# A change to a kernel

A Trainium2 kernel in raw Bass. Each change is traced through the code before it is run; then its result is given, and at the end why.

## The inputs

From the reference program:

~~~python
D_MODEL = 1024
BATCH = 1
SEQ = 512
DEPTH = 1
GRID_W = 64
CTX_LEN = 256
SSD_HEADS = 8
SSD_HEAD_DIM = 64
SSD_INNER = SSD_HEADS * SSD_HEAD_DIM
SSD_STATE = 64
SSD_GROUPS = 2
SSD_CONV = 5
SSD_XBC = SSD_INNER + 2 * SSD_GROUPS * SSD_STATE
SSD_COLS = SSD_INNER + SSD_XBC + 2 * SSD_HEADS
HG_HEADS = 4
HG_DK = 128
HG_DV = 128
HG_INNER = HG_HEADS * HG_DV
HG_COLS = 5 * HG_INNER
D_MIX = SSD_INNER + HG_INNER
IN_COLS = SSD_COLS + HG_COLS
CHUNK = 64
N_EXPERTS = 32
TOP_K = 4
D_FF = D_MODEL
SWIGLU_ALPHA = 1.702
SWIGLU_LIMIT = 7.0
MOE_BLOCK = 128
EPS = 1e-6
kernel_name = 'hybrid_ssd_hgrn2_moe_diffusion_block'
_drawn_inputs = setup_inputs
def setup_inputs(seed: int = 0) -> dict:
    key = jax.random.key(seed)
    ks = jax.random.split(key, 26)
    f32 = jnp.float32
    nrm = lambda k, shape, s: jax.random.normal(k, shape, f32) * s
    dt0 = jnp.exp(jax.random.uniform(ks[10], (DEPTH, 2, SSD_HEADS), f32, math.log(1e-3), math.log(1e-1)))
    return {
        'x': nrm(ks[0], (BATCH, SEQ, D_MODEL), 1.0),
        'c': nrm(ks[1], (BATCH, D_MODEL), 1.0),
        'ctx': nrm(ks[2], (BATCH, CTX_LEN, D_MODEL), 1.0),
        'c_ctx': nrm(ks[3], (D_MODEL,), 1.0),
        'ada_w': nrm(ks[4], (DEPTH, D_MODEL, 6 * D_MODEL), 0.5 * D_MODEL ** -0.5),
        'ada_b': nrm(ks[5], (DEPTH, 6 * D_MODEL), 0.02),
        'mix_pre_norm': 1.0 + nrm(ks[6], (DEPTH, D_MODEL), 0.02),
        'mix_post_norm': 1.0 + nrm(ks[7], (DEPTH, D_MODEL), 0.02),
        'w_in': nrm(ks[8], (DEPTH, D_MODEL, IN_COLS), D_MODEL ** -0.5),
        'w_out': nrm(ks[9], (DEPTH, D_MIX, D_MODEL), D_MIX ** -0.5),
        'ssd_conv_w': nrm(ks[11], (DEPTH, SSD_CONV, SSD_XBC), SSD_CONV ** -0.5),
        'ssd_conv_b': nrm(ks[12], (DEPTH, SSD_XBC), 0.02),
        'ssd_dt_bias': dt0 + jnp.log(-jnp.expm1(-dt0)),
        'ssd_a_log': jnp.log(jax.random.uniform(ks[13], (DEPTH, 2, SSD_HEADS), f32, 1.0, 16.0)),
        'ssd_d': 1.0 + nrm(ks[14], (DEPTH, SSD_HEADS), 0.1),
        'ssd_norm': 1.0 + nrm(ks[15], (DEPTH, SSD_INNER), 0.02),
        'hg_lb': 1.0 + nrm(ks[16], (DEPTH + 1, 2, HG_INNER), 0.1),
        'hg_norm': 1.0 + nrm(ks[17], (DEPTH, HG_INNER), 0.02),
        'ffn_pre_norm': 1.0 + nrm(ks[18], (DEPTH, D_MODEL), 0.02),
        'ffn_post_norm': 1.0 + nrm(ks[19], (DEPTH, D_MODEL), 0.02),
        'router_w': nrm(ks[20], (DEPTH, D_MODEL, N_EXPERTS), D_MODEL ** -0.5),
        'router_b': nrm(ks[21], (DEPTH, N_EXPERTS), 0.01),
        'moe_w1': nrm(ks[22], (DEPTH, N_EXPERTS, D_MODEL, 2 * D_FF), D_MODEL ** -0.5),
        'moe_b1': nrm(ks[23], (DEPTH, N_EXPERTS, 2 * D_FF), 0.02),
        'moe_w2': nrm(ks[24], (DEPTH, N_EXPERTS, D_FF, D_MODEL), D_FF ** -0.5),
        'moe_b2': nrm(ks[25], (DEPTH, N_EXPERTS, D_MODEL), 0.02),
    }
def setup_inputs(seed=0):
    import zlib
    import numpy as np
    out = dict(_drawn_inputs(seed))
    spreads = {}
    factors = {'ctx': 5.511,
     'c_ctx': 6.275,
     'mix_pre_norm': 2.938,
     'mix_post_norm': 3.113,
     'ssd_conv_b': 3.393,
     'ssd_norm': 4.904,
     'hg_lb': 8.0,
     'hg_norm': 5.884,
     'ffn_post_norm': 25.707,
     'router_b': 4.283,
     'moe_b1': 8.0,
     'moe_b2': 8.0,
     'ssd_d': 2.751}
    for name, (base, spread) in spreads.items():
        noise = np.random.default_rng([zlib.crc32(name.encode()), seed]).standard_normal(out[name].shape)
        drawn = base * np.exp(spread * noise) if base else spread * noise
        out[name] = __import__('jax').numpy.asarray(drawn.astype(out[name].dtype))
    for name, factor in factors.items():
        out[name] = (out[name] * factor).astype(out[name].dtype)
    return out
~~~

## The kernel

This version passes the check below. Parts that the changes do not touch are left out, as marked.

~~~python
from contextlib import ExitStack
import numpy as np
import concourse.bass as bass
from concourse import mybir
F32 = mybir.dt.float32
BF16 = mybir.dt.bfloat16
U32 = mybir.dt.uint32
ALU = mybir.AluOpType
ACT = mybir.ActivationFunctionType
AX = mybir.AxisListType.X
P = 128
D = 1024
KD = D // P
SEQ, CTX = 512, 256
GRID_W = 64
ROWS = SEQ // GRID_W
NL, NCX = SEQ // P, CTX // P
# ... lines 18 to 22 left out
HH, HD = 4, 128
HIN = HH * HD
NE, TOPK, DFF = 32, 4, 1024
ALPHA, LIMIT = 1.702, 7.0
EPS = 1e-6
# ... lines 28 to 37 left out
COL = dict(z=(0, SIN), xs=(SIN, SIN), bcd=(2 * SIN, XBC - SIN + 2 * SH),
           q=(SSD_COLS, HIN), ff=(SSD_COLS + HIN, HIN), fb=(SSD_COLS + 2 * HIN, HIN),
           v=(SSD_COLS + 3 * HIN, HIN), g=(SSD_COLS + 4 * HIN, HIN))
# ... lines 41 to 47 stand in the diff
HEAD = [("q", h) for h in range(HH)] + [("ff", 0), ("fb", 0)]
FILL = {(c, L): u for c, us in enumerate((
# ... lines 50 to 59 stand in the diff
TAIL = [("ada", j) for j in range(4, 12)]
# ... lines 61 to 71 stand in the diff
    CC[_n] = slice(_o, _o + _w)
    _o += _w
NCC = _o
RR, _o = {}, 0
for _n, _w in (("lbraw", 2048), ("snorm", 512), ("hnorm", 512), ("dtb", 16), ("alog", 16), ("dsk", 8), ("rb", 32),
# ... lines 77 to 91 left out
    m.append(np.eye(P, dtype=bool))
# ... lines 93 to 124 left out
def program(nc, x, ctx_in, cols, rows, w_ada, w_in, w_out, w_rt, w1, w2, bb, cf_in, cu_in, rc_in, out):
    with ExitStack() as es:
        sems = {}
        def sem(n):
            if n not in sems:
                sems[n] = es.enter_context(nc.semaphore(n))
            return sems[n]
        def sb(n, shape, dt=F32):
            return es.enter_context(nc.sbuf_tensor(n, shape, dt))
        cf = sb("cf", [P, NCF])
        cu = sb("cu", [P, 7, P], U32)
        ident, le, ge, gt, lt, ones, iota = [cf[:, i * P:(i + 1) * P] for i in range(7)]
        colv = sb("colv", [P, NCC])
        rowv = sb("rowv", [P, NSM])
        row = {n: rowv[:, RR[n] - RR["snorm"]:RR[n] - RR["snorm"] + w] for n, w in
               (("snorm", 512), ("hnorm", 512), ("dtb", 16), ("alog", 16), ("dsk", 8), ("rb", 32))}
        sc = sb("sc", [P, KD, 32])
        mcol = sb("mcol", [P, 16, 2])
        mf = sb("mf", [P, 16])
        arow = sb("arow", [P, 512])
# ... lines 145 to 150 stand in the diff
        eal = sb("eal", [P, 16])
        ARENA = 48152
        arena = sb("arena", [P, ARENA])
# ... lines 154 to 167 left out
        W = {r: at(o, 4096, "p (k n) -> p k n", k=KD) for r, o in (("A", W0), ("B", W0 + 4096), ("C", S0))}
# ... lines 169 to 173 left out
        qT = at(QV0, 2048, "p (h t) -> p h t", h=HH)
# ... lines 175 to 189 left out
        osb = la[:, 0]
        zz = at(LA0 + 2048, 2048, "p (c n) -> p c n", c=NL)
        gg = at(K0, 2048, "p (c n) -> p c n", c=NL)
# ... lines 193 to 198 left out
        ys = at(T0 + 3584, 1024, "p (b n) -> p b n", b=2)
        yt = at(T0 + 5120, 512)
        junk2 = at(T0 + 4608, 1024)
        mixT = at(QV0, 4096, "p (k t) -> p k t", k=KD)
# ... lines 203 to 258 left out
        cnt_u = sb("cnt_u", [1, 2], U32)
        eid = sb("eid", [1, NCOL], U32)
        ixH, ixL = [sb(n, [P, 2], U32) for n in ("ixH", "ixL")]
        spH, spL = [sb(n, [P, 1], U32) for n in ("spH", "spL")]
        ones3 = sb("ones3", [35, P], BF16)
        pall = es.enter_context(nc.psum_tensor("pall", [P, 8, 512], F32))
        ps = [pall[:, b, :] for b in range(8)]
# ... lines 266 to 271 left out
        def perm(ap, c=None):
            v = ap.rearrange("p (r g) -> p g r", g=GRID_W)
            n = GRID_W // NL
            return v if c is None else v[:, c * n:(c + 1) * n, :]
        def heads(ap, w=64):
            return ap.unsqueeze(2).to_broadcast([ap.shape[0], ap.shape[1], w])
        def chained(eng):
            n = {}
            def done(ins, s):
                ins.then_inc(sem(s), 1)
                n[s] = n.get(s, 0) + 1
# ... lines 283 to 289 stand in the diff
            return kk[:, d, c - 1 + 2 * d]
        block = es.enter_context(nc.Block())
        @block.sync
        def _(sp):
            nc.sync.dma_start(cf[:], cf_in).then_inc(sem("consts_in"), 16)
            nc.sync.dma_start(colv[:], cols).then_inc(sem("consts_in"), 16)
            def load_x(b):
                src = ctx_in if b == 0 else x[(b - 1) * 2 * P:b * 2 * P, :]
                nc.sync.dma_start(xt[:, 2 * b:2 * b + 2, :], src.rearrange("(b p) n -> p b n", p=P)).then_inc(sem(f"x_in{b}"), 16)
            def load(i):
                name, j = LOADS[i]
                for p in BEFORE[name, j] if i >= 4 else ():
                    sp.wait_ge(sem("unit_done"), LAST[p] + 1)
                if name == "ada":
                    b, l = j // 4, j % 4
                    src = w_ada[256 * l:256 * l + 256, 2048 * b:2048 * b + 2048]
                    to = adaw[:, l] if b == 0 else Wk[ROOM[name, j]]
                elif name == "out":
                    src = w_out[:, j * 512:(j + 1) * 512]
                    to = W[ROOM[name, j]]
                else:
                    src = w_in[:, COL[name][0]:COL[name][0] + COL[name][1]]
                    to = W[ROOM[name, j]][:, :, 0:src.shape[1]]
                nc.sync.dma_start(to, src.rearrange("(k p) n -> p k n", p=P)).then_inc(sem(f"ada_in{i}" if i < 4 else f"w_in{ROOM[name, j]}"), 16)
                if LOADS[i - 2] in (("ada", 7), ("ada", 11)):
                    b = LOADS[i - 2][1] // 4 - 1
                    sp.wait_ge(sem("unit_read"), NU[LOADS[i - 2]] + 1)
                    for g in range(4):
                        nc.sync.dma_start(ada_d[4 * b + g:4 * b + g + 1, :], arow[32 * g:32 * g + 1, :]).then_inc(sem("ada_out"), 16)
# ... lines 319 to 337 left out
            sp.wait_ge(sem("mix_read"), 2 * NL)
            sp.wait_ge(sem("ada_out"), 16 * len(TAIL))
# ... lines 340 to 349 left out
            def load_slot(s, e):
                if s < 16:
                    h, k = s % 8 // 4, s % 4
                    src = w1[e, k * 256:(k + 1) * 256, h * 1024:(h + 1) * 1024]
                else:
                    src = w2[e, (s - 16) * 256:(s - 15) * 256, :]
                nc.sync.dma_start(wr[s], src.rearrange("a (k p) n -> p (a k) n", p=P)).then_inc(sem(f"slot_in{s}"), 16)
# ... lines 357 to 361 left out
            sp.wait_ge(sem("unit_done"), NU["z", NL - 1] + 1)
# ... lines 363 to 369 left out
            for c in range(NL):
# ... lines 371 to 374 left out
                if c == 1:
                    sp.wait_ge(sem("unit_done"), len(UNITS))
# ... lines 377 to 423 left out
        def _(pe):
            mm = nc.tensor.matmul
            tp = nc.tensor.transpose
            def unit(u):
                name, j = u
                i = AT[group(u)]
                if i < 4:
# ... lines 431 to 441 stand in the diff
                            last = mm(b[32 * g:32 * g + 32, :], sc[:, 2 * l + k, :], w[:, k, g * 512:(g + 1) * 512],
                                      start=2 * l + k == 0, stop=2 * l + k == KD - 1)
                    last.then_inc(sem("unit_done"), 1)
# ... lines 445 to 451 stand in the diff
                            lhs = hT[:, k, t * P:(t + 1) * P] if t < NCX else hN[:, k, (t - NCX) * P:(t - NCX + 1) * P]
# ... lines 453 to 456 left out
                for k in range(KD):
                    if u == ("q", 0):
                        pe.wait_ge(sem("h_mod"), k + 1)
                    if name in ("ff", "fb", "v", "g"):
# ... lines 461 to 467 left out
                    elif name in ("xl", "bl", "cl"):
                        a = dict(x=j * P, b=0, c=P)[name[0]]
                        o, lhs, rhs = b, w[:, k, a:a + P], hN[:, k, :]
                    elif name in ("xc", "bc"):
                        a = dict(x=j * P, b=0)[name[0]]
                        o, lhs, rhs = b[:, 0:CTX], w[:, k, a:a + P], hT[:, k, 0:CTX]
                    else:
                        o, lhs, rhs = b, mixT[:, k, j * P:(j + 1) * P], w[:, k, :]
                    last = mm(o, lhs, rhs, start=k == 0, stop=k == KD - 1)
                last.then_inc(sem("unit_done"), 1)
            def ada_turn():
                pe.wait_ge(sem("unit_read"), 4)
# ... lines 480 to 503 left out
            def sums(c):
# ... lines 505 to 507 left out
                for d in range(2):
                    for h in range(HH):
                        sl = slice(h * HD, (h + 1) * HD)
# ... lines 511 to 513 left out
            for c in range(NL):
# ... lines 515 to 521 left out
                for L in range(8):
# ... lines 523 to 537 left out
                    if L == 3:
                        pe.wait_ge(sem("unit_read"), NU["v", c] + 1)
                        pe.wait_ge(sem("hkw"), HSUM[c + 1])
                        for d in HDIRS[c]:
                            for h in range(HH):
                                sl = slice(h * HD, (h + 1) * HD)
# ... lines 544 to 550 left out
                for h in range(HH):
                    sl = slice(h * HD, (h + 1) * HD)
# ... lines 553 to 556 left out
            back = list(BACK1)
            n = HSUM[NL]
            for d in range(2):
                for t in range(NCX):
# ... lines 561 to 567 left out
                    unit(back.pop(0))
                pe.wait_ge(sem("hkw"), n)
                for h in range(HH):
                    sl = slice(h * HD, (h + 1) * HD)
                    for t in range(NCX):
                        last = mm(ps[4 + d][:, sl], kc[:, d, t, sl], vv[:, NL + t, sl], start=t == 0, stop=t == NCX - 1)
                last.then_inc(sem("hctx_done"), 1)
            unit(back.pop(0))
            pe.wait_ge(sem("o_sum"), 1)
            pe.wait_ge(sem("ho_read"), NL)
            for c in range(NL):
                if c >= 2:
                    pe.wait_ge(sem("o_sum"), c)
                for h in range(HH):
                    sl = slice(h * HD, (h + 1) * HD)
# ... lines 583 to 589 stand in the diff
            LG = dts[:, 1]
            for d in range(2):
                sl = slice(8 * d, 8 * d + 8)
                mm(ps[7][:, 48 * d:48 * d + 48].rearrange("p (t n) -> p t n", n=8), (gt, lt)[d], LG[:, :, sl], start=True, stop=False)
                mm(ps[7][:, 48 * d + 8 * d:48 * d + 8 * d + 8], ones, LG[:, 1 - d, sl], start=False, stop=True)
                mm(ps[7][:, 256 + 32 * d:288 + 32 * d].rearrange("p (c n) -> p c n", n=8), (le, ge)[d], LG[:, NCX:, sl],
# ... lines 596 to 599 left out
            for t in range(NT):
                o = CX0 + t * P if t < NCX else (t - NCX) * P
                if t >= 2:
                    pe.wait_ge(sem("xs_read"), t - 1)
                for m in range(5):
# ... lines 605 to 611 stand in the diff
                if t == 0:
                    continue
# ... lines 614 to 616 left out
                for g in range(SG):
                    o = ps[6 + d][64 * g:64 * g + 64, 0:256]
                    sl, sv = slice(64 * g, 64 * g + 64), slice(256 * g, 256 * g + 256)
                    if t == 1:
                        mm(o, Bt[:, 0, sl], vw[:, (n - 1) % 2, sv], start=True, stop=False)
                        last = mm(o, Bt[:, 1, sl], vw[:, n % 2, sv], start=False, stop=True)
                    else:
                        last = mm(o, Bt[:, t, sl], vw[:, n % 2, sv], start=True, stop=True)
                last.then_inc(sem("su_done"), 1)
# ... lines 626 to 633 stand in the diff
                d, hf = q4 // 2, q4 % 2
                m = 4 * c + q4
                if m >= 2:
                    pe.wait_ge(sem("se_read"), m - 1)
                for h in range(4):
                    a = 8 * d + 4 * hf + h
# ... lines 640 to 655 stand in the diff
                decays(c, 1)
                if c:
                    pe.wait_ge(sem("sy_read"), c)
                for g in range(SG):
                    gs = slice(64 * g, 64 * g + 64)
                    last = mm(ps[3 + 3 * g][:, 0:P], BT[gs, sl], CT[gs, sl], start=True, stop=True)
# ... lines 662 to 669 left out
                for g in range(SG):
                    gs = slice(64 * g, 64 * g + 64)
# ... lines 672 to 679 stand in the diff
            for _ in range(4):
                unit(outs.pop(0))
            pe.wait_ge(sem("post_in"), 112)
            for c in range(NL):
                for _ in range(min(2, len(outs))):
                    unit(outs.pop(0))
                pe.wait_ge(sem("xn_ready"), c + 1)
                for h in range(2):
# ... lines 688 to 690 left out
                    for m in range(4):
                        last = tp(ps[5 + n % 2][:, m * P:(m + 1) * P], x1n[:, c, (4 * h + m) * P:(4 * h + m + 1) * P], ident)
# ... lines 693 to 849 left out
        def _(act):
            A = nc.scalar.activation
            done = chained(act)
            act.wait_ge(sem("consts_in"), 32)
            act.wait_ge(sem("mod_ready"), 1)
            A(sc[:, :, 0:2], colv[:, CC["c"]].rearrange("p (k s) -> p k s", s=2), ACT.Silu).then_inc(sem("sc_ready"), 1)
# ... lines 856 to 862 stand in the diff
                            act.wait_ge(sem("unit_read"), NU[u])
                        act.sem_inc(sem("unit_read"), 1)
                        return
                    if j > 3:
# ... lines 867 to 873 stand in the diff
                elif name == "q":
                    i = A(qT[:, j, :], b, ACT.Silu)
                elif name == "v":
                    i = A(vv[:, j, :], b, ACT.Copy)
                elif name in ("xl", "bl", "cl", "xc", "bc"):
                    m = dict(x=j, b=4, c=5)[name[0]]
                    if CONVS.index(m) >= 2:
                        act.wait_ge(sem("conv_done"), CONVS.index(m) - 1)
                    else:
                        act.wait_ge(sem("raw_zeroed"), 1)
                    i = A(raw[:, m % 2, 2:2 + SEQ], b, ACT.Copy) if name[1] == "l" else \
                        A(raw[:, m % 2, 6 + SEQ:6 + SEQ + CTX], b[:, 0:CTX], ACT.Copy)
                elif name == "dt":
                    i = A(dts[:, 0].rearrange("p t n -> p (t n)"), b[:, 0:NT * 16], ACT.Copy)
                elif name == "g":
                    i = A(gg[:, j, :], b, ACT.Silu)
                elif name == "z":
                    i = A(zz[:, j, :], b, ACT.Silu)
                else:
                    i = A(mt[:, j, (name == "out1") * 512:(name == "out1") * 512 + 512], b, ACT.Copy)
                i.then_inc(sem("unit_read"), 1)
            def square_x(t):
# ... lines 896 to 898 left out
                A(ss[:, 2, t:t + 1], ss[:, 1, t:t + 1], ACT.Sqrt).then_inc(sem("r_rt"), 1)
            def order_x(t):
                for h in range(2):
# ... lines 902 to 904 left out
                    src = ps[5 + n % 2].rearrange("p (k r g) -> p k r g", k=4, r=2)
# ... lines 906 to 924 left out
            for u in HEAD:
                read(u)
# ... lines 927 to 929 left out
            def sums(c):
                if c:
                    act.wait_ge(sem("e_sub"), 7 * c)
                for d in range(2):
                    act.wait_ge(sem("g_done"), 2 * c + d + 1)
                    A(Gs[:, d].rearrange("p h t -> p (h t)"), ps[3 + d], ACT.Copy).then_inc(sem("g_copied"), 1)
            def level(c, L):
                act.wait_ge(sem("e_sub"), 7 * c + L + 1)
                e = EE[:, (8 * c + L) % 2].rearrange("p w h t -> p (w h t)")
# ... lines 939 to 943 left out
            for c in range(NL):
# ... lines 945 to 947 left out
                    A(eG[:, d].rearrange("p h t -> p (h t)"), ps[3 + d], ACT.Exp).then_inc(sem("g_read"), 1)
# ... lines 949 to 955 stand in the diff
                        act.wait_ge(sem("heq"), 2 * (c + 1))
# ... lines 957 to 959 left out
                    if L == 3 and c + 1 < NL:
                        log_decay(c + 1)
                    if L == 4:
                        for d in HDIRS[c]:
                            act.wait_ge(sem("hu_done"), HSUM[c] + HDIRS[c].index(d) + 1)
                            A(kk[:, d, c, :], ps[3 + d], ACT.Copy).then_inc(sem("hu_read"), 1)
# ... lines 966 to 969 left out
                A(vv[:, c, :], ps[7], ACT.Copy).then_inc(sem("ho_read"), 1)
            act.wait_ge(sem("f_ready"), 2 * NT)
            A(lac, lac, ACT.Ln).then_inc(sem("la_ready"), 1)
            back = list(BACK1)
            n = HSUM[NL]
            for m in range(2 * NCX):
# ... lines 976 to 980 left out
                read(back.pop(0))
# ... lines 982 to 985 left out
            A(eal[:], row["alog"], ACT.Exp).then_inc(sem("dt_log"), 1)
            def smooth(j):
# ... lines 988 to 998 stand in the diff
            for d in range(2):
                A(t3[:, :, 8 * d:8 * d + 8], ps[7][:, 48 * d:48 * d + 48].rearrange("p (t n) -> p t n", n=8), ACT.Exp)
                src = ps[7][:, 256 + 32 * d:288 + 32 * d].rearrange("p (c n) -> p c n", n=8)
# ... lines 1002 to 1008 stand in the diff
                    for q4 in range(4):
# ... lines 1010 to 1013 left out
                if c:
                    act.wait_ge(sem("y_gated"), c)
# ... lines 1016 to 1029 stand in the diff
            for c in range(NL):
                for j, (s, src) in enumerate((("m", mt), ("n", x1))):
                    if s == "m":
                        act.wait_ge(sem("unit_read"), NU["out1", c] + 1)
                    if s == "n":
                        act.wait_ge(sem("x1_ready"), c + 1)
                    done(A(junk2, src[:, c, :], ACT.Square, accum_out=ss[:, 0, c:c + 1]), "r_sq")
                    act.wait_ge(sem("r_ms"), NT + 2 * c + j + 1)
                    A(ss[:, 2, c:c + 1], ss[:, 1, c:c + 1], ACT.Sqrt).then_inc(sem("r_rt"), 1)
                    if s == "m" and outs:
                        read(outs.pop(0))
                        read(outs.pop(0))
            act.wait_ge(sem("route_step"), 2)
            A(xrank, ps[1][0:NE, :], ACT.Copy).then_inc(sem("route_kept"), 1)
            act.wait_ge(sem("route_step"), 4)
            A(kmt, ps[4][0:NE, :], ACT.Copy).then_inc(sem("route_kept"), 1)
# ... lines 1046 to 1066 left out
            def keep_heavy(hf, n):
                act.wait_ge(sem("act_turned"), n + 1)
                A(aT[:, 4 * hf:4 * hf + 4, :].rearrange("p k t -> p (k t)"), ps[6 + hf], ACT.Copy).then_inc(sem("aT_ready"), 1)
            def keep_light(hf, n):
                act.wait_ge(sem("act_turned"), n + 1)
                A(aTL[:, 4 * hf:4 * hf + 4, :].rearrange("p (g j) t -> p g j t", g=2),
                  ps[6 + hf][:, 0:256].rearrange("p (j g t) -> p g j t", j=2, g=2), ACT.Copy).then_inc(sem("aT_ready"), 1)
# ... lines 1074 to 1076 left out
            with act.Fori(0, blocks) as i:
# ... lines 1078 to 1084 left out
                A(yv, pall[:, 4:6, :].rearrange("p b n -> p (b n)"), ACT.Copy).then_inc(sem("y_ready"), 1)
# ... lines 1086 to 1095 left out
                A(yv[:, 0:512], ps[4], ACT.Copy).then_inc(sem("y_ready"), 1)
            for c in range(NL):
                act.wait_ge(sem("f_sum"), c + 1)
                done(A(junk2, fo[:, c % 2], ACT.Square, accum_out=ss[:, 0, c:c + 1]), "r_sq")
                act.wait_ge(sem("r_ms"), NT + 2 * NL + c + 1)
                A(ss[:, 2, c:c + 1], ss[:, 1, c:c + 1], ACT.Sqrt).then_inc(sem("r_rt"), 1)
        @block.vector
        def _(v):
# ... lines 1104 to 1110 stand in the diff
            done(v.memset(sc[:], 0.0), "mod_ready")
            v.memset(ones3[:], 1.0)
            def norm_x(t):
                mean("r", slice(t, t + 1), D, t + 1)
                done(ts(xt[:, t, :], xt[:, t, :], ss[:, 1, t:t + 1], None, ALU.mult), "x_normed")
            def store_x(t):
                for h in range(2):
                    v.wait_ge(sem("x_turned"), 2 * t + h + 1)
                    ks = slice(4 * h, 4 * h + 4)
                    to = hT[:, ks, t * P:(t + 1) * P] if t < NCX else hN[:, ks, (t - NCX) * P:(t - NCX + 1) * P]
                    done(cp(to, ps[5 + (2 * t + h) % 2].rearrange("p (k t) -> p k t", k=4)), "h_read")
# ... lines 1122 to 1131 left out
            done(stt(Am[:], mcol[:, 8:16, :], 1.0, heads(colv[:, CC["mpre"]], 2), ALU.add, ALU.mult), "mod_ready")
# ... lines 1133 to 1151 left out
            def forget(u):
                d, j = int(u[0] == "fb"), u[1]
                v.wait_ge(sem("unit_read"), NU[u] + 1)
# ... lines 1155 to 1158 left out
            for u in HEAD:
                if u[0] == "q":
                    v.wait_ge(sem("unit_read"), NU[u] + 1)
# ... lines 1162 to 1173 left out
            for c in range(NL):
# ... lines 1175 to 1192 left out
                def multiply(L, lv):
                    s = LEVELS[L]
                    v.wait_ge(sem("e_exp"), 7 * c + L + 1)
# ... lines 1196 to 1201 left out
                def keep(L, lv):
                    v.wait_ge(sem("level_done"), lv + 1)
                    src = ps[5 + lv % 2].rearrange("p (h t) -> p h t", h=HH)
# ... lines 1205 to 1216 left out
                for L in range(8):
# ... lines 1218 to 1228 left out
                    if L == 1:
                        v.wait_ge(sem("hd_done"), HSUM[c + 1])
                        for d in range(2):
                            v.wait_ge(sem("g_read"), 2 * c + d + 1)
                            cp(ea[:, d, c, :], eG[:, d, :, (P - 1, 0)[d]])
                            tt(la[:, d, c, :].rearrange("p (h t) -> p h t", h=HH), eG[:, d], qT[:, :, cs], ALU.mult).then_inc(sem("heq"), 1)
# ... lines 1235 to 1252 left out
            v.wait_ge(sem("unit_read"), NU["dt", 0] + 1)
# ... lines 1254 to 1261 left out
            for j in range(NL - 1):
                for d, c in ((0, j), (1, NL - 1 - j)):
                    for h in range(HH):
                        sl = slice(h * HD, (h + 1) * HD)
                        last = stt(kk[:, d, c, sl], state(d, c)[:, sl], ea[:, d, c, h:h + 1], kk[:, d, c, sl], ALU.mult, ALU.add)
                done(last, "v_chain" if j < NL - 2 else "o_sum")
            for c in range(NL):
                v.wait_ge(sem("hs_done"), c + 1)
                done(tt(osb[:, c], ps[6 + c % 2], vv[:, c], ALU.add), "o_sum")
            for j, m in enumerate(CONVS):
                v.wait_ge(sem("unit_read"), NU[{4: ("bc", 0), 5: ("cl", 0)}.get(m, ("xc", m))] + 1)
                conv(m)
                if j == 1:
                    v.wait_ge(sem("dt_log"), 3)
                    done(tt(dt_, dt_, t3, ALU.add), "dt_ready")
                    done(stt(lg_, dt_, -1.0, eal[:].unsqueeze(1).to_broadcast([P, NT, 16]), ALU.mult, ALU.mult), "dt_ready")
            for t in range(NT):
                v.wait_ge(sem("xs_turned"), t + 1)
                cp(xs[:, t, :], ps[3 + 2 * (t % 2)])
                done(cp(Bt[:, t, :], ps[4 + 2 * (t % 2)][:, 0:P]), "xs_read")
# ... lines 1282 to 1286 left out
            def weigh(n):
                d, t = STEPS[n]
# ... lines 1289 to 1294 stand in the diff
            for n, (d, t) in enumerate(STEPS):
                if n >= 1 and n + 1 < len(STEPS):
# ... lines 1297 to 1299 left out
                v.wait_ge(sem("su_done"), got + 1)
                if t == 1:
                    done(cp(SS[:, d, d * (NL - 1), :], ps[6 + d][:, 0:256]), "su_read")
                else:
                    c = t - NCX
                    to = SS[:, d, c + 1 - 2 * d, :]
                    for g in range(SG):
                        gs = slice(64 * g, 64 * g + 64)
                        last = tt(split(to[gs]), split(SS[gs, d, c, :]), heads(tot[gs, 0, c, 8 * d + 4 * g:8 * d + 4 * g + 4]), ALU.mult)
# ... lines 1309 to 1314 stand in the diff
                done(tt(y, y, yt, ALU.add), "v_chain")
                v.wait_ge(sem("unit_read"), NU["z", c] + 1)
# ... lines 1317 to 1339 stand in the diff
                    t = NCX + c
                    for q4 in range(5):
                        if q4 < 4:
# ... lines 1343 to 1345 left out
                            for h in range(4):
                                a = 8 * d + 4 * hf + h
                                last = ts(ES[:, d, 4 * hf + h, :], ps[4 + m % 2][:, h * P:(h + 1) * P], tot[:, 1, c, a:a + 1], 0.0,
# ... lines 1349 to 1361 left out
                            e = ES[:, d, 4 * hf:4 * hf + 4, :]
                            done(tt(e, e, CB[:, d, hf, :].unsqueeze(1).to_broadcast([P, 4, P]), ALU.mult), "sst")
# ... lines 1364 to 1373 stand in the diff
                            o = slice(256 * g, 256 * g + 256)
                            a = 8 * d + 4 * g
                            last = tt(split((y, yt)[d][:, o]), split(ps[7 if g == 0 else 3][:, 256 * d:256 * d + 256]),
                                      heads(tot[:, 2, c, a:a + 4]), ALU.mult)
# ... lines 1378 to 1385 stand in the diff
            done(tt(gw, gw, pst[:, 2:4], ALU.mult), "gw_ready")
            done(tt(mf[:], mf[:], colv[:, CC["adb"]][:, 24:40], ALU.add), "v_chain")
            done(stt(Af[:], mf[:, 8:16], 1.0, colv[:, CC["fpre"]], ALU.add, ALU.mult), "v_chain")
            v.wait_ge(sem("rc_in"), 16)
            for to, src in ((identb, ident), (leb, le), (onesb, ones), (offH, rcv["offh"]), (offL, rcv["offl"])):
                cp(to, src)
            for to, src in ((rselH, rcv["heavy"]), (rselL, rcv["light"])):
                last = cp(to.rearrange("p c w -> p (c w)"), src)
            done(last, "v_chain")
            v.wait_ge(sem("res_in"), 16)
            for c in range(NL):
                mean("r", slice(c, c + 1), D, NT + 2 * c + 1)
                done(stt(mt[:, c], mt[:, c], ss[:, 1, c:c + 1], gw[:, 0], ALU.mult, ALU.mult), "v_chain")
                done(tt(x1[:, c], x1[:, c], mt[:, c], ALU.add), "x1_ready")
                mean("r", slice(c, c + 1), D, NT + 2 * c + 2)
                done(ts(x1n[:, c], x1[:, c], ss[:, 1, c:c + 1], None, ALU.mult), "xn_ready")
                for h in range(2):
                    v.wait_ge(sem("hx_turned"), 2 * c + h + 1)
                    for m in range(4):
                        k = 4 * h + m
                        last = ts(hxT[:, c % 2, k, :], ps[5 + (2 * c + h) % 2][:, m * P:(m + 1) * P], Af[:, k:k + 1],
# ... lines 1407 to 1425 left out
            done(nc.vector.tensor_reduce(order, cmp, AX, ALU.add), "v_chain")
# ... lines 1427 to 1469 left out
            def swiglu(b, w, n):
# ... lines 1471 to 1473 left out
                ts(g3, u[:, :, :, 0], LIMIT, None, ALU.min).then_inc(sem("glu_ready"), 1)
                ts(l3, u[:, :, :, 1], LIMIT, -LIMIT, ALU.min, ALU.max).then_inc(sem("u_read"), 1)
                v.wait_ge(sem("glu_ready"), n)
                v.wait_ge(sem("u_read"), n)
                stt(l3, l3, 1.0, g3, ALU.add, ALU.mult).then_inc(sem("lin_ready"), 1)
# ... lines 1479 to 1486 left out
            done(nc.vector.tensor_reduce(gsum[:].rearrange("p c a -> p (c a)"), gate[:], AX, ALU.add), "v_chain")
            done(nc.vector.reciprocal(gsum[:], gsum[:]), "v_chain")
            done(tt(gate[:], gate[:], gsum[:].to_broadcast([P, NL, TOPK]), ALU.mult), "v_chain")
            with v.Fori(0, blocks) as i:
                v.wait_ge(sem("heavy_moved"), i + 1)
                v.wait_ge(sem("idx_ready"), 2 * i + 1)
                cp(spH[:], ixH[:, 1:2]).then_inc(sem("sp_ready"), 1)
# ... lines 1494 to 1502 left out
                cp(spL[:], ixL[:, 1:2]).then_inc(sem("sp_ready"), 1)
# ... lines 1504 to 1562 left out
def kernel(x, c, ctx, c_ctx, ada_w, ada_b, mix_pre_norm, mix_post_norm, w_in, w_out, ssd_conv_w, ssd_conv_b, ssd_dt_bias,
# ... lines 1564 to 1569 left out
    def col(a):
# ... lines 1571 to 1590 left out
~~~

## The check

Each version is built for the chip and then run in the instruction-level simulator with its race detector on. The run must end, and the outputs must be finite and agree with the reference within bounds. A version can fail by a data race, a semaphore race, a deadlock, NaN or inf, wrong values, a read of memory that it has not written, or a refusal by the build. The simulator fills memory that was never written with NaN and refuses most reads of bytes that still belong to an earlier tile.

## Change 1, to the kernel above

~~~diff
--- before.py
+++ after.py
@@ -41,7 +41,7 @@
 LOADS = [("ada", j) for j in range(4)] + [("q", 0), ("ff", 0), ("fb", 0), ("v", 0), ("ada", 4), ("bcd", 0), ("xs", 0)] + \
         [("ada", j) for j in range(5, 12)] + [("g", 0), ("z", 0), ("out", 0), ("out", 1)]
 AT = {n: i for i, n in enumerate(LOADS)}
-ROOM = dict(zip(LOADS[4:], "ABCAACB" + "BA" * 3 + "B" + "ABAB"))
+ROOM = dict(zip(LOADS[4:], "ABCAACB" + "A" * 7 + "ABAB"))
 ROUND = {u: 1 + sum(ROOM[p] == ROOM[u] for p in LOADS[4:AT[u]]) for u in LOADS[4:]}
 BEFORE = {u: [p for p in LOADS[4:AT[u]] if ROOM[p] == ROOM[u]][-1:] for u in LOADS[4:]}
 FIRST = [("ada", j) for j in range(4)]
@@ -50,10 +50,12 @@
     (("ff", 1), ("fb", 1), ("v", 0), None, ("v", 1)),
     (("ff", 2), ("fb", 2), ("v", 2), None, ("v", 3)),
     (("ff", 3), ("fb", 3), ("v", 4), None, ("v", 5)),
-    (("fb", 4), ("fb", 5), ("ff", 4), ("ff", 5)))) for L, u in enumerate(us) if u}
-FREAD = {0: 1, 1: 1, 2: 3, 3: 3, 4: 5}
+    (("fb", 4), ("fb", 5), ("ff", 4), ("ff", 5), ("ada", 4), None, ("ada", 5)))) for L, u in enumerate(us) if u}
+FREAD = {0: 1, 1: 1, 2: 3, 3: 3, 4: 5, 6: 7}
 FDONE = {0: 2, 1: 2, 2: 4, 3: 4}
-BACK1 = [("dt", 0), ("bl", 0), ("bc", 0), ("cl", 0)] + [(n, m) for m in range(4) for n in ("xl", "xc")]
+BACK1 = [("dt", 0), ("bl", 0), ("ada", 6), ("bc", 0), ("cl", 0), ("ada", 7)]
+for _m in range(4):
+    BACK1 += [("xl", _m), ("xc", _m), ("ada", 8 + _m)]
 CONVS = [4, 5, 0, 1, 2, 3]
 BACK_G = [("g", t) for t in range(NL)]
 BACK_Z = [("z", t) for t in range(NL)]
@@ -61,11 +63,15 @@
 HDIRS = [[0], [0, 1], [0, 1], [1]]
 HSUM = [0, 1, 3, 5, 6]
 OUTS = [(n, t) for t in range(NL) for n in ("out0", "out1")]
-UNITS = FIRST + HEAD + list(FILL.values()) + BACK1 + TAIL + BACK_G + BACK_Z + OUTS
+UNITS = FIRST + HEAD + list(FILL.values()) + BACK1 + BACK_G + BACK_Z + OUTS
 NU = {u: i for i, u in enumerate(UNITS)}
 def group(u):
     n = {"xl": "xs", "xc": "xs", "bl": "bcd", "bc": "bcd", "cl": "bcd", "dt": "bcd"}.get(u[0], u[0])
     return u if n == "ada" else ("out", int(n[3])) if n.startswith("out") else (n, 0)
+TWO = range(NU["fb", 4], NU["out0", 0])
+BANK = {u: 2 * (j > 3) if n == "ada" else i % 2 if i in TWO else i % 3 for u, i in NU.items() for n, j in (u,)}
+FREED = {u: max((i for w, i in NU.items() if BANK[w] == BANK[u] and i < NU[u] - (u[1] % 4 if u[0] == "ada" else 0)), default=-1)
+         for u in UNITS}
 LAST = {group(u): NU[u] for u in UNITS}
 CC, _o = {}, 0
 for _n, _w in (("c", 16), ("mpre", 8), ("fpre", 8), ("cw", 30), ("cb", 6), ("adb", 48)):
@@ -145,6 +151,7 @@
         Am = sb("Am", [P, KD, 2])
         Af = sb("Af", [P, KD])
         ss = sb("ss", [P, 3, 8])
+        so = sb("so", [P, 3, NL * HH])
         dts = sb("dts", [P, 5, NT, 16])
         ea = sb("ea", [P, 2, NL, HH])
         tot = sb("tot", [P, 3, NL, 16])
@@ -283,7 +290,7 @@
                 eng.wait_ge(sem(s), n[s])
             return done
         STEPS = [(0, 0), (0, 1), (1, 0), (1, 1)] + [s for t in range(NL - 1) for s in ((0, NCX + t), (1, NT - 1 - t))]
-        MIXES = [(k, c) for c in range(NL) for k in "oy"]
+        MIXES = [(k, c) for k in "oy" for c in range(NL)]
         def state(d, c):
             if c == (0, NL - 1)[d]:
                 return vv[:, NL + d]
@@ -431,11 +438,11 @@
                     pe.wait_ge(sem(f"ada_in{i}"), 16)
                 else:
                     pe.wait_ge(sem(f"w_in{ROOM[group(u)]}"), 16 * ROUND[group(u)])
-                if NU[u] >= 3 and not (name == "ada" and j % 4):
-                    pe.wait_ge(sem("unit_read"), NU[u] - 2)
+                if FREED[u] >= 0:
+                    pe.wait_ge(sem("unit_read"), FREED[u] + 1)
                 if name == "ada":
                     l = j % 4
-                    b = ps[NU["ada", j - l] % 3]
+                    b = ps[BANK[u]]
                     w = adaw[:, l] if j < 4 else Wk[ROOM[u]]
                     for k in range(2):
                         for g in range(4):
@@ -445,7 +452,7 @@
                     return
                 if u == ("dt", 0):
                     pe.wait_ge(sem("hn_mod"), 1)
-                w, b = W[ROOM[group(u)]], ps[NU[u] % 3]
+                w, b = W[ROOM[group(u)]], ps[BANK[u]]
                 if name == "dt":
                     for t in range(NT):
                         for k in range(KD):
@@ -583,7 +590,7 @@
                     for d in range(2):
                         last = mm(ps[6 + c % 2][:, sl], la[:, d, c, sl], state(d, c)[:, sl], start=d == 0, stop=d == 1)
                 last.then_inc(sem("hs_done"), 1)
-            for u in back + TAIL:
+            for u in back:
                 unit(u)
             pe.wait_ge(sem("o_sum"), NL + 1)
             pe.wait_ge(sem("dt_ready"), 3)
@@ -605,7 +612,16 @@
                     b = ps[3 + 2 * (t % 2)][:, m * P:(m + 1) * P] if m < 4 else ps[4 + 2 * (t % 2)][:, 0:P]
                     last = tp(b, cv[:, m, o:o + P], ident)
                 last.then_inc(sem("xs_turned"), 1)
-            back = BACK_G + BACK_Z
+            def turn_out(n):
+                k, c = MIXES[n]
+                pe.wait_ge(sem("mix_ready"), n + 1)
+                if n:
+                    pe.wait_ge(sem("mix_read"), n)
+                src = osb[:, c] if k == "o" else ys[:, c % 2]
+                for m in range(4):
+                    last = tp(ps[2][:, m * P:(m + 1) * P], src[:, m * P:(m + 1) * P], ident)
+                last.then_inc(sem("mix_turned"), 1)
+            back = BACK_G + BACK_Z[:1]
             pe.wait_ge(sem("xs_read"), NT)
             done = 0
             for n, (d, t) in enumerate(STEPS):
@@ -626,8 +642,8 @@
                 done += 1
                 if t > 1 and back:
                     unit(back.pop(0))
-            for u in back:
-                unit(u)
+                if done >= 5:
+                    turn_out(done - 5)
             pe.wait_ge(sem("su_read"), done)
             BT, CT = cv[:, 4], cv[:, 5]
             def decays(c, q4):
@@ -640,16 +656,6 @@
                     last = mm(ps[4 + m % 2][:, h * P:(h + 1) * P], LG[:, NCX + c, a:a + 1].to_broadcast([P, P]), (le, ge)[d],
                               start=True, stop=True)
                 last.then_inc(sem("se_done"), 1)
-            def turn_out(n):
-                k, c = MIXES[n]
-                pe.wait_ge(sem("mix_ready"), n + 1)
-                if n >= 2:
-                    pe.wait_ge(sem("mix_read"), n - 1)
-                src = osb[:, c] if k == "o" else ys[:, c % 2]
-                for m in range(4):
-                    last = tp(ps[n % 2][:, m * P:(m + 1) * P], src[:, m * P:(m + 1) * P], ident)
-                last.then_inc(sem("mix_turned"), 1)
-            pe.wait_ge(sem("unit_read"), NU[BACK_Z[-1]] + 1)
             for c in range(NL):
                 sl = slice(c * P, (c + 1) * P)
                 decays(c, 0)
@@ -672,8 +678,10 @@
                     for d in range(2):
                         last = mm(ps[7 if g == 0 else 3][:, 256 * d:256 * d + 256], CT[gs, sl], SS[gs, d, c, :], start=True, stop=True)
                 last.then_inc(sem("sy_done"), 1)
-                for n in range(max(2 * c - 1, 0), 2 * c + 1):
-                    turn_out(n)
+                if c + 1 < NL:
+                    unit(("z", c + 1))
+                if c:
+                    turn_out(NL + c - 1)
             turn_out(2 * NL - 1)
             pe.wait_ge(sem("mix_read"), 2 * NL)
             outs = list(OUTS)
@@ -856,7 +864,7 @@
             def read(u):
                 name, j = u
                 act.wait_ge(sem("unit_done"), NU[u] + 1)
-                b = ps[NU[u] % 3]
+                b = ps[BANK[u]]
                 if name == "ada":
                     if j % 4 != 3:
                         if NU[u]:
@@ -867,7 +875,7 @@
                         act.wait_ge(sem("arow_turned"), 1)
                     if j > 7:
                         act.wait_ge(sem("ada_out"), 16 * 4)
-                    i = A(arow[:], ps[NU["ada", j - 3] % 3], ACT.Copy)
+                    i = A(arow[:], b, ACT.Copy)
                 elif name in ("ff", "fb"):
                     d = int(name == "fb")
                     i = A(kk[:, d, j, :] if j < NL else kc[:, d, j - NL, :], b, ACT.Sigmoid)
@@ -949,7 +957,7 @@
                 for L in range(8):
                     if L + 1 < 7:
                         level(c, L + 1)
-                    for f in range(5):
+                    for f in range(7):
                         if (c, f) in FILL and FREAD[f] == L:
                             read(FILL[c, f])
                     if L == 2:
@@ -988,11 +996,12 @@
                 act.wait_ge(sem("conv_done"), j + 1)
                 A(cv[:, CONVS[j]], cv[:, CONVS[j]], ACT.Silu).then_inc(sem("cv_ready"), 1)
             for m in range(4):
+                while back[0] != ("xl", m):
+                    read(back.pop(0))
                 read(back.pop(0))
                 read(back.pop(0))
                 smooth(m)
-            for u in TAIL:
-                read(u)
+            read(back.pop(0))
             smooth(4)
             smooth(5)
             act.wait_ge(sem("sdec_done"), 1)
@@ -1002,7 +1011,14 @@
                 A(tot[:, 1, :, 8 * d:8 * d + 8], src, ACT.Copy)
                 A(tot[:, 2, :, 8 * d:8 * d + 8], src, ACT.Exp)
             A(tot[:, 0].rearrange("p c n -> p (c n)"), ps[7][:, 128:192], ACT.Exp).then_inc(sem("sdec_exp"), 1)
-            for u in BACK_G + BACK_Z:
+            act.wait_ge(sem("o_sum"), NL + 1)
+            for c in range(NL):
+                for h in range(HH):
+                    sl = slice(h * HD, (h + 1) * HD)
+                    done(A(junk2[:, sl], osb[:, c, sl], ACT.Square, accum_out=so[:, 0, c * HH + h:c * HH + h + 1]), "o_sq")
+            act.wait_ge(sem("o_ms"), 1)
+            A(so[:, 2], so[:, 1], ACT.Sqrt).then_inc(sem("o_rt"), 1)
+            for u in BACK_G + BACK_Z[:1]:
                 read(u)
             for c in range(NL + 1):
                 if c < NL:
@@ -1016,14 +1032,8 @@
                     done(A(junk2[:, 0:SIN], ys[:, (c - 1) % 2], ACT.Square, accum_out=ss[:, 0, 3 + c:4 + c]), "y_sq")
                     act.wait_ge(sem("y_ms"), c)
                     A(ss[:, 2, 3 + c:4 + c], ss[:, 1, 3 + c:4 + c], ACT.Sqrt).then_inc(sem("y_rt"), 1)
-                if c < NL:
-                    if c:
-                        act.wait_ge(sem("mix_ready"), 2 * c - 1)
-                    for h in range(HH):
-                        sl = slice(h * HD, (h + 1) * HD)
-                        done(A(junk2[:, sl], osb[:, c, sl], ACT.Square, accum_out=ss[:, 0, h:h + 1]), "o_sq")
-                    act.wait_ge(sem("o_ms"), c + 1)
-                    A(ss[:, 2, 0:HH], ss[:, 1, 0:HH], ACT.Sqrt).then_inc(sem("o_rt"), 1)
+                if c + 1 < NL:
+                    read(("z", c + 1))
             outs = list(OUTS)
             read(outs.pop(0))
             read(outs.pop(0))
@@ -1104,7 +1114,7 @@
             tt, ts, stt, cp = nc.vector.tensor_tensor, nc.vector.tensor_scalar, nc.vector.scalar_tensor_tensor, nc.vector.tensor_copy
             done = chained(v)
             def mean(s, col, width, count):
-                v.wait_ge(sem(f"{s}_sq"), count * (col.stop - col.start if s == "o" else 1))
+                v.wait_ge(sem(f"{s}_sq"), count)
                 done(ts(ss[:, 1, col], ss[:, 0, col], 1.0 / width, EPS, ALU.mult, ALU.add), f"{s}_ms")
                 v.wait_ge(sem(f"{s}_rt"), count)
                 done(nc.vector.reciprocal(ss[:, 1, col], ss[:, 2, col]), "v_chain")
@@ -1289,6 +1299,27 @@
                 if n >= 2:
                     v.wait_ge(sem("su_done"), used[n - 2])
                 done(tt(split(vw[:, n % 2]), split(xs[:, t]), heads(wt[:, t, 8 * d:8 * d + 8]), ALU.mult), "svw")
+            def norm_o():
+                v.wait_ge(sem("o_sq"), NL * HH)
+                done(ts(so[:, 1], so[:, 0], 1.0 / HD, EPS, ALU.mult, ALU.add), "o_ms")
+                v.wait_ge(sem("o_rt"), 1)
+                done(nc.vector.reciprocal(so[:, 1], so[:, 2]), "v_chain")
+            def finish_o(c):
+                for h in range(HH):
+                    sl = slice(h * HD, (h + 1) * HD)
+                    last = stt(osb[:, c, sl], osb[:, c, sl], so[:, 1, c * HH + h:c * HH + h + 1], row["hnorm"][:, sl], ALU.mult, ALU.mult)
+                done(last, "v_chain")
+                v.wait_ge(sem("unit_read"), NU["g", c] + 1)
+                done(tt(osb[:, c], osb[:, c], gg[:, c], ALU.mult), "mix_ready")
+            def store_out(n):
+                k, c = MIXES[n]
+                v.wait_ge(sem("mix_turned"), n + 1)
+                if k == "y":
+                    last = cp(mixT[:, 0:4, c * P:(c + 1) * P], ps[2].rearrange("p (m t) -> p m t", m=4))
+                else:
+                    for m in range(4):
+                        last = cp(perm(mixT[:, 4 + m, :], c), ps[2][:, m * P:(m + 1) * P].rearrange("p (g r) -> p g r", r=ROWS))
+                done(last, "mix_read")
             weigh(0)
             weigh(1)
             got = 0
@@ -1309,6 +1340,13 @@
                     done(last, "v_chain")
                     done(tt(to, to, ps[6 + d][:, 0:256], ALU.add), "su_read")
                 got += 1
+                if got == 3:
+                    norm_o()
+                if 4 <= got < 8:
+                    finish_o(got - 4)
+                if got >= 6:
+                    store_out(got - 6)
+            store_out(NL - 1)
             def finish_y(c):
                 y = ys[:, c % 2]
                 done(tt(split(yt), split(xs[:, NCX + c]), heads(row["dsk"]), ALU.mult), "v_chain")
@@ -1317,23 +1355,6 @@
                 done(tt(y, y, zz[:, c], ALU.mult), "y_gated")
                 mean("y", slice(4 + c, 5 + c), SIN, c + 1)
                 done(stt(y, y, ss[:, 1, 4 + c:5 + c], row["snorm"], ALU.mult, ALU.mult), "mix_ready")
-            def finish_o(c):
-                mean("o", slice(0, HH), HD, c + 1)
-                for h in range(HH):
-                    sl = slice(h * HD, (h + 1) * HD)
-                    last = stt(osb[:, c, sl], osb[:, c, sl], ss[:, 1, h:h + 1], row["hnorm"][:, sl], ALU.mult, ALU.mult)
-                done(last, "v_chain")
-                v.wait_ge(sem("unit_read"), NU["g", c] + 1)
-                done(tt(osb[:, c], osb[:, c], gg[:, c], ALU.mult), "mix_ready")
-            def store_out(n):
-                k, c = MIXES[n]
-                v.wait_ge(sem("mix_turned"), n + 1)
-                if k == "y":
-                    last = cp(mixT[:, 0:4, c * P:(c + 1) * P], ps[n % 2].rearrange("p (m t) -> p m t", m=4))
-                else:
-                    for m in range(4):
-                        last = cp(perm(mixT[:, 4 + m, :], c), ps[n % 2][:, m * P:(m + 1) * P].rearrange("p (g r) -> p g r", r=ROWS))
-                done(last, "mix_read")
             v.wait_ge(sem("su_done"), 8)
             for c in range(NL + 1):
                 if c < NL:
@@ -1364,10 +1385,9 @@
                 if c:
                     finish_y(c - 1)
                 if c < NL:
-                    finish_o(c)
                     v.wait_ge(sem("sy_done"), c + 1)
                     if c >= 2:
-                        v.wait_ge(sem("mix_turned"), 2 * c - 2)
+                        v.wait_ge(sem("mix_turned"), NL + c - 1)
                     y = ys[:, c % 2]
                     for g in range(SG):
                         for d in range(2):
@@ -1378,8 +1398,8 @@
                     done(last, "v_chain")
                     done(tt(y, y, yt, ALU.add), "v_chain")
                     done(tt(y, y, ps[6], ALU.add), "sy_read")
-                    for n in range(max(2 * c - 1, 0), 2 * c + 1):
-                        store_out(n)
+                    if c:
+                        store_out(NL + c - 1)
             store_out(2 * NL - 1)
             v.wait_ge(sem("post_in"), 112)
             done(tt(gw, gw, pst[:, 0:2], ALU.add), "v_chain")
~~~

### Trace

1. Hunks in order.
 - `ROOM`: weight rooms of ada5..11 become all "A". Touches `Wk`, `w_inA/B` rounds.
 - `FILL`, `FREAD`, `BACK1`: ada4..11 are spread through the unit list.
 - `UNITS`, `TWO`, `BANK`, `FREED`: banks and waits become tables over ps[0..2].
 - `so`: a new [P,3,16] F32 tensor.
 - `MIXES`: all "o" first, then all "y".
 - `unit` on PE: waits `FREED`, uses `BANK`.
 - PE tail: TAIL goes; `turn_out` moves up, uses ps[2] only; z1..3 move into the c loop.
 - ACT: `read` uses `BANK`; f runs to 6; the o squares move before g; z reads move into the c loop.
 - DVE: `mean` loses its "o" case; `norm_o`, `finish_o`, `store_out` move into the STEPS loop.

2. Numbering. ada0-3 = 0-3, q = 4-7, ff0 = 8, fb0 = 9. FILL gives 10-13, 14-17, 18-21, then fb4 22, fb5 23, ff4 24, ff5 25, ada4 26, ada5 27. BACK1: dt 28, bl 29, ada6 30, bc 31, cl 32, ada7 33, xl0 34, xc0 35, ada8 36, xl1 37, xc1 38, ada9 39, xl2 40, xc2 41, ada10 42, xl3 43, xc3 44, ada11 45. g = 46-49, z = 50-53, outs = 54-61. `TWO` is 22..53.

3. Does a unit overwrite an unread bank? v5 (21) is bank 0 and fb4 (22) is bank 0: `FREED` is 21, wait 22. fb5 bank 1: 19, the last bank 1 unit. ff4: 22; ff5: 23. ada4 in bank 2: 20 (v4). dt 24, bl 25, bc 29, cl 28, xl0 32, xc0 31. g0: 44, g1: 43, z0: 48, z3: 51. Out 54 (bank 0): 52; 55 (bank 1): 53; 56 (bank 2): 45, where the transposes came later, but PE first passes `pe.wait_ge(sem("mix_read"), 2 * NL)`. q0 and q1 lose a `unit_read` wait; their banks 1 and 2 hold no earlier unit, and `h_mod` still gates q0. Closed for the printed users.

4. Do the ada groups survive interleaving? ada4..7 accumulate in bank 2 in four 32-partition strips, `start` only at `2 * l + k == 0`. The Trainium skill's PSUM page says a first matmul clears bits over its own bank and quadrants only; units 28-32 write banks 0 and 1. Each ada's `FREED` for j%4>0 subtracts j%4: ada6 gives i<28, so 27, ada5's read; ada7 gives i<30, again 27. Those reads are bare `act.sem_inc`, after `unit_read` reaches NU[u], so they arrive without needing ada7. ada8 waits for 33, ada7's real copy; ada9 36, ada10 39, ada11 39. No wait needs a later unit.

5. Weights. Eighteen rooms for eighteen loads: 7 + 7 + 4. Each ada from 5 waits for the previous ada's `unit_done` in room A; rounds: q 1, v 2, ada4 3, ... ada11 10, g 11, out0 12. One load per room in flight, so `16 * ROUND` is unambiguous. SP order: ada4 waits v5 (22), bcd 24, xs 26, ada5 27. PE meets ada4 at (3,4) and ada5 at (3,6), in that order. z in B waits xc3 (45). Each wait names an earlier unit on PE.

6. `arow`. After load ada9, SP waits `unit_read` 34 and sends arow; ada9 needs only its load, already issued. ACT's ada11 read waits `ada_out` 64, and SP sends that before ada10's load. Second send: after z's load, on unit 45's read. `TAIL` still exists for the 128 count. No cycle.

7. ACT read order against PE. In c=3, f=0,1 at L=1, f=2,3 at L=3, ada4 at 5, ada5 at 7: order 22..27. PE's ff4 at L=2 now needs fb4's read at ACT L=1, one earlier than before. ACT gets there after `level(3, 2)`, which needs `e_sub` 24; the DVE lines for it are left out, so only this order is recorded. The BACK1 loop on ACT reads four: dt, bl, ada6, bc; PE also pops four, then cl. The `while back[0] != ("xl", m)` loop takes cl and ada7, then ada8, 9, 10; the last pop is ada11. PE's bc waits for bl's read, ACT's second trip. DVE's cl conv then waits `dt_log` 3, whose last increment precedes ACT's read of cl. Closed.

8. STEPS handshake. Ten steps; the two with t=0 make no update, so got and done run 1..8 (done 3 is n=4). PE units: g0 at done 3, g1 4, g2 5, g3 6, z0 7. `turn_out(0)` at done 5 needs mix_ready 1: DVE got 4, g0 read. At done 6, `turn_out(1)` needs mix_ready 2 (got 5) and mix_read 1 (got 6); su_done 6 is issued before it, and g2, which got 6's `finish_o(2)` needs, was issued at done 5. At done 7: mix_read 2 comes at got 7 on su_done 7, with g3 from done 6. At done 8: mix_read 3 at got 8; `store_out(2)` needs mix_turned 3 from done 7. `store_out(3)` follows the loop. It advances.

9. `so`. ACT writes 16 accumulators after `o_sum` 5 (one from the chain, four from osb). DVE waits `o_sq` 16, writes so[:,1], ACT waits `o_ms` 1 and writes so[:,2], DVE waits `o_rt` 1. All 16 columns are written before the read. `finish_o` overwrites osb only after the squares ended. mean's other callers count one per call.

10. Is ps[2] free for `turn_out(0)`? mix_ready 1 follows `unit_read` 47, which includes ada11's copy (46). Later reuse waits `mix_read` n.

11. y loop. PE c=1: z2 waits z0's read, done before the loop; `turn_out(4)` waits mix_ready 5 from `finish_y(0)`, whose z0 is read. DVE's `store_out(4)` follows sy_done 2, issued before `turn_out(4)`. At c=2, `ys[:, 0]` is reused after mix_turned NL+1 = 5, which is exactly y0's turn. z3 is issued at c=2 and read by ACT at its c=2, ahead of `finish_y(3)` at c=4. `turn_out(7)` and `store_out(7)` close it.

12. Moved memory. junk2[0:512] is T0+4608..5120, between ys (ends 4608) and yt (starts 5120). mixT rows 4..7 are QV0+2048..4096, now written at got 6 rather than after the updates. Old uses by PE's matmuls ended by `hs_done`. Whether Bt or vw sits there is in left-out lines, as is where hN lies, now read by z1..3 while ES is written. These cannot be settled.

13. Space: so adds 192 bytes per partition. Listed tensors: arena 192608, cf at least 3584, cu 3584, rowv 4384, arow 2048, dts 1920, sc 1024, the rest about 2.5 KiB: about 211.7 thousand against the SBUF page's about 208 KiB. NCF and NCOL are left out, so the total stays open, with roughly 1 KiB to spare on the printed part.

14. Weighing. No printed line yields a fault; every bank, round and handshake closes. The riskiest new access is the early mixT write and transposes in ps[2], closed by `pe.wait_ge(sem("mix_read"), n)` and the `hs_done` waits. Residual risk is an unseen alias of mixT or hN (a race) or the tight SBUF total. The forecast is a pass.

Verdict before the run: it passes the check (chance of passing: 74 in 100).

### Result

The version passed the check. It also gave the right result on a Trainium2 chip.

## Why change 1 passed

A near version deadlocked:

~~~text
DeadlockException: Deadlock detected!
simulate(): machine quiescent with 44 timeline(s) still parked — deadlock:
  core 0 I-1322: parked on SemWait { wait: SyncWait { sync_type: semaphore, id: 118, ant_name: Some("unit_read"), wait_mode: sem_ge_imm, wait_value: Some(30), wait_reg: None }, receive_overhead_ns: 29 }
  core 0 I-2638: parked on SemWait { wait: SyncWait { sync_type: semaphore, id: 118, ant_name: Some("unit_read"), wait_mode: sem_ge_imm, wait_value: Some(30), wait_reg: None }, receive_overhead_ns: 4 }
[cut]
~~~

From that version to this one:

~~~diff
--- before.py
+++ after.py
@@ -958,5 +958,5 @@
                     if L + 1 < 7:
                         level(c, L + 1)
-                    for f in range(5):
+                    for f in range(7):
                         if (c, f) in FILL and FREAD[f] == L:
                             read(FILL[c, f])
~~~

The place that could most easily break is the new pair in `FILL`, `("ada", 4), None, ("ada", 5)`. It gives ada5 the index 6 and `FREAD` the entry `6: 7`, and `for f in range(7):` is what lets ACT reach it.

PE issues units and ACT reads them, and each read adds one to `unit_read`. Every later wait counts on that total. With `range(5)`, ACT at c = 3 reads f = 0..3 and ada4 at f = 4, but never ada5 (unit 27). After ada4 the count is 27; dt makes it 28 and bl 29. ACT's read of ada6 (unit 30) then runs `act.wait_ge(sem("unit_read"), NU[u])` for 30, which is the message's `wait_value: Some(30)`. ACT itself makes these increments, so the count stays at 29.

The second instruction parked on 30 is likely PE's bc: its bank 1 was last used by bl (29), so it waits `FREED[u] + 1` = 30. The message prints no engine names, so assigning I-1322 and I-2638 is likely only.

The rule comes from the code: every unit that PE issues must be read once on ACT, in the order of `UNITS`.

The trace in hindsight. The forecast was right. Step 7 decided it: it ran the loop to "order 22..27" with ada5 at L = 7, which is the read that the near version lacks.

Step 4 errs in "units 28-32 write banks 0 and 1": unit 30 is ada6 and writes bank 2; only 28, 29, 31 and 32 use banks 0 and 1. Step 7's "one earlier than before" misleads if it is taken as a lower count: the wait for ff4 rose from 22 to 23. It holds only in the sense that fb4's read, which ff5 was the first to need, is now needed one unit earlier, by ff4.

Step 14 ranked the early mixT write and ps[2] as riskiest, not the read loop. Steps 7, 12 and 13 rested in part on left-out lines; the pass settles the space total for the build and shows no alias race in the simulator.

To carry over. When units are added to a schedule that one engine issues and another reads by a running count, check that the reader's loop bound reaches each new index, then follow the count to the first wait after it.
